# A change to a kernel

A Trainium2 kernel in raw Bass. Each change is traced through the code before it is run; then its result is given, and at the end why.

## The inputs

From the reference program:

~~~python
D_MODEL = 1024
BATCH = 1
SEQ = 256
DEPTH = 1
HEAD_DIM = 64
GRID_W = 64
NA_HEADS = 8
NA_KH_MAX = 8
NA_KW = 16
NA_QCB = NA_KW
NA_SPAN = 2 * NA_KW
SW_HEADS = 8
SW_KV_HEADS = 2
SW_WINDOW = 128
SW_BLOCK = 128
T5_BUCKETS = 32
T5_MAX_DIST = 128
FFN_HIDDEN = -(-8 * D_MODEL // (3 * 256)) * 256
A_W = NA_HEADS * HEAD_DIM
B_QW = SW_HEADS * HEAD_DIM
B_KVW = SW_KV_HEADS * HEAD_DIM
IN_WIDTHS = [A_W, A_W, A_W, B_QW, B_KVW, B_KVW, D_MODEL, D_MODEL]
IN_WIDTH = sum(IN_WIDTHS)
IN_SPLITS = list(np.cumsum(IN_WIDTHS)[:-1])
RMS_EPS = 1e-6
NEG_INF = -1e30
CHUNK = 64
MIX_WIDTH = D_MODEL
RET_WIDTH = MIX_WIDTH // 2
RWKV_WIDTH = MIX_WIDTH - RET_WIDTH
RET_HEADS = 4
RET_HEAD_DIM = RET_WIDTH // RET_HEADS
RWKV_HEAD_DIM = 64
RWKV_HEADS = RWKV_WIDTH // RWKV_HEAD_DIM
DECAY_LORA = 64
AAA_LORA = 64
GATE_LORA = 128
RWKV_COLS = 3 * RWKV_WIDTH + DECAY_LORA + AAA_LORA + GATE_LORA
IN_COLS = 4 * RET_WIDTH + RWKV_COLS
N_GROUPS = 4
EXPERTS_PER_GROUP = 8
TOP_K = 2
def setup_inputs(seed=0):
    out = dict(first_inputs(seed))
    for name, value in second_inputs(seed + 1).items():
        if name != "x":
            out[name + "_2"] = value
    return out
def setup_inputs(seed=0):
    import zlib
    import numpy as np
    out = dict(_drawn_inputs(seed))
    spreads = {}
    factors = {'q_norm_a': 3.502,
     'k_norm_a': 3.23,
     'q_norm_b': 4.144,
     'k_norm_b': 4.974,
     'sink_b': 6.514,
     't5_table': 3.097,
     'ret_gn_gain_2': 3.738,
     'rwkv_k_k_2': 3.939,
     'rwkv_gn_gain_2': 7.001,
     'norm2_gain_2': 2.877,
     'b_route_group_2': 8.0,
     'b_route_expert_2': 3.577,
     'final_norm_gain_2': 2.852}
    for name, (base, spread) in spreads.items():
        noise = np.random.default_rng([zlib.crc32(name.encode()), seed]).standard_normal(out[name].shape)
        drawn = base * np.exp(spread * noise) if base else spread * noise
        out[name] = __import__('jax').numpy.asarray(drawn.astype(out[name].dtype))
    for name, factor in factors.items():
        out[name] = (out[name] * factor).astype(out[name].dtype)
    return out
~~~

## The kernel

This version passes the check below. Parts that the changes do not touch are left out, as marked.

~~~python
from contextlib import ExitStack
import numpy as np
import concourse.bass as bass
from concourse import mybir
F32 = mybir.dt.float32
F32R = mybir.dt.float32r
I32 = mybir.dt.int32
ALU = mybir.AluOpType
ACT = mybir.ActivationFunctionType
AX = mybir.AxisListType.X
P = 128
T = 256
NT = T // P
D = 1024
# ... lines 15 to 17 left out
EPS = 1e-6
# ... lines 19 to 27 left out
RET_H, RET_D = 4, 128
# ... lines 29 to 33 left out
E = 32
EG = 4
CAP = 32
NG = E // EG
# ... lines 38 to 42 left out
QUAD = 2 * SLOT
NQ = 4
B0 = NSLOT * SLOT
def layout(*fields, base=0):
    at, out = base, {}
# ... lines 48 to 57 left out
LE = layout(("G", 256), ("Gw", 256), ("sg", 512), ("h", 512), ("GT", 256), ("gap", 256))
# ... lines 59 to 78 left out
ROWS = layout(("sink", 8), ("brt", 36), ("ret_gn", 512), ("rw_gn", 512))
def constants():
# ... lines 81 to 106 left out
    half = RET_D // 2
# ... lines 108 to 120 left out
def t5_one_hot():
    rel = np.arange(-(T - 1), T + 1)
    half, exact = 16, 8
# ... lines 124 to 275 left out
def build(nc, A, out):
# ... lines 277 to 284 left out
    MB = [b for b in range(8) if b not in last]
    MB += last
    with ExitStack() as ctx:
        def sb(name, shape, dt=F32):
            return ctx.enter_context(nc.sbuf_tensor(name, shape, dt))
        def sem(name):
            return ctx.enter_context(nc.semaphore(name))
# ... lines 292 to 301 left out
        xn = sb("xn", [P, NT, D])
# ... lines 303 to 311 left out
        st = sb("st", [P, 256])
        rt = sb("rt", [P, 1024])
        cnt = sb("cnt", [P, 2], I32)
        gain3 = sb("gain3", [P, DK])
        psum = ctx.enter_context(nc.psum_tensor("psum", [P, 8, 512], F32))
# ... lines 317 to 348 left out
        eps_col = st[:, 176:179]
# ... lines 350 to 386 left out
        quad = [piece(QUAD * n, EG, 4 * 512) for n in range(NQ)]
        quad = [[q[:, j] for j in range(EG)] for q in quad]
# ... lines 389 to 395 left out
        GT = area(LE, "GT", NT, P, of=spent)
        sg, hh = (spent[:, LE[n][0]:LE[n][1]] for n in ("sg", "h"))
        hhT = area(LE, "sg", 4, P, of=spent)
        final_gain = rows[:, ROWS["ret_gn"][0]:ROWS["ret_gn"][0] + D]
        dd = featL[:, 4:8, :].rearrange("p a b -> p (a b)").rearrange("p (n c) -> p n c", n=2)
        SPLIT = {2: (featL[:, 4:8, :].rearrange("p a b -> p (a b)"), spent[:, LE["sg"][0]:LE["h"][1]]),
                 3: (final_gain, late[:], spent[:, LE["GT"][0]:LE["gap"][1]])}
        def held(at, j, lo):
            if at < NQ + 2:
                return quad[at][j][:, lo:lo + 512]
# ... lines 406 to 419 left out
        e2, gp, w1, w2 = (rt[:, 598 + 2 * n:600 + 2 * n] for n in range(4))
# ... lines 421 to 431 left out
        down0_filled = sem("down0_filled")
# ... lines 433 to 445 left out
        rms_ready = sem("rms_ready")
# ... lines 447 to 476 left out
        count_ready = sem("count_ready")
        quad_in = [[sem(f"quad_in{n}_{k}") for k in range(4)] for n in range(NQ + 1)]
        quad_in.append([sem("x_place_in")])
        quad_in.append({j: sem(f"split_place_in{j}") for j in SPLIT})
        pieces_read = sem("pieces_read")
        onehot_ready = sem("onehot_ready")
        shares_ready = sem("shares_ready")
        at_copied = sem("at_copied")
        u_first = sem("u_first")
        y_first = sem("y_first")
        centre_ready = sem("centre_ready")
        merge_ready = sem("merge_ready")
        oh1_ready = sem("oh1_ready")
        gathered = sem("gathered")
        xg_ready = sem("xg_ready")
        silu_ready = sem("silu_ready")
# ... lines 493 to 499 stand in the diff
        d1_ready = sem("d1_ready")
        scattered = sem("scattered")
        shifted = sem("shifted")
        factor_ready = sem("factor_ready")
        out_ready = sem("out_ready")
        out_done = sem("out_done")
        rpb = A["rpb"]
        RPB = rpb.shape[1]
        rpb_copies = nc.dram_tensor("rpb_copies", (8, GRID_W, RPB), F32, kind="Internal").ap()
# ... lines 509 to 512 left out
        def unit(name, *parts):
            uname[name] = len(units)
            units.append(parts)
# ... lines 516 to 520 left out
        unit(("br", 0), (0, 4, D, kxn(A["w_branch_a"], 0, D)))
        unit(("br", 1), (0, 4, D, kxn(A["w_branch_b"], 0, D)))
# ... lines 523 to 527 left out
        for u in range(-(-FFK // 4)):
            kn = min(4, FFK - 4 * u)
            unit(("down", u), (0, kn, D, A["w_down"][512 * u:512 * u + kn * P, :].rearrange("(k p) n -> p k n", p=P)))
# ... lines 531 to 538 left out
        for n, parts in enumerate(units):
            loads_so_far[n % NSLOT] += 16 * len(parts)
            unit_level.append(loads_so_far[n % NSLOT])
# ... lines 542 to 556 left out
        last_fill[("down", 5)] = ("down", 1, 1)
# ... lines 558 to 563 left out
        def chunk(name, c, view, hi, last):
            chunk_of[name, c] = len(chunks)
            chunks.append((name, view, hi))
            chunk_last.append(last)
# ... lines 568 to 588 left out
        for n in range(FFK // 2):
            chunk(("down", n // 2), n % 2, lambda of, n=n: wview(("down", n // 2), 0, of)[:, 2 * (n % 2):2 * (n % 2) + 2, :],
                  ring[(FFK + n) % 4],
                  ("down", 1, 1) if n == FFK // 2 - 1 else None)
# ... lines 593 to 601 left out
        before, taken = [], {}
        for g, (_, _, hi) in enumerate(chunks):
            before.append(taken.get(hi))
# ... lines 605 to 633 left out
        def bank(*key):
            return psum[:, index[key] % 8, :]
# ... lines 636 to 638 left out
            def link(self, ins):
                ins.then_inc(self.sem, 1)
                self.n += 1
                self.eng.wait_ge(self.sem, self.n)
# ... lines 643 to 649 left out
        moe_w = {"gate": A["w_gate_2"], "up": A["w_up_2"], "down": A["w_down_2"]}
        QUADS_PER_GROUP = 6
        ALLQ = NG * QUADS_PER_GROUP
        PLACES = (2, 3, 1, 0)
        ONCE = (2, 1, 2, 2)
        FIRST = [(*PLACES, NQ, NQ + 1)] * 2 + [(PLACES[0], NQ + 2, *PLACES[1:], NQ)] * 2
        def once(r, pair, q, j):
            return isinstance(r, int) and isinstance(pair, int) and pair * 12 + q < NQ + ONCE[j]
        def quad_place(r, pair, q, j):
            if not isinstance(r, int):
                return PLACES[q % NQ]
            if once(r, pair, q, j):
# ... lines 662 to 667 stand in the diff
            return [quad[at][j][:, 512 * n:512 * n + 512] for n in range(4)] if (at, j) in SPACED else [quad[at][j]]
# ... lines 669 to 674 stand in the diff
                return 16 + more
            return pair * (3 * 16) + ((q - ONCE[j]) // NQ + 1) * 16 + more
        GATHERS = ((6, (0, 1)), (5, (2, 3)), (7, (4, 5, 6, 7)))
        GATHERED_AT = ((0, 0), (0, 2), (1, 0))
        def bc(ap, n):
            return ap.unsqueeze(len(ap.shape)).to_broadcast([*ap.shape, n])
        @block.sync
        def _(sp):
            for t in range(NT):
                nc.sync.dma_start(x[:, t, :], A["x"][t * P:(t + 1) * P, :]).then_inc(x_in[t], 16)
            for n, parts in enumerate(units):
                if n >= NSLOT:
                    old = names[n - NSLOT]
                    if old in last_fill:
                        wait_filled(sp, *last_fill[old])
                    else:
                        sp.wait_ge(down_read, 2 * old[1] + 2)
                if n == 0:
                    off, k, w, src = parts[0]
                    for h in range(2):
                        cols_ = slice(w // 2 * h, w // 2 * (h + 1))
                        nc.sync.dma_start(piece(off, k, w)[:, :, cols_], src[:, :, cols_]).then_inc((first_in, slot_in[0])[h], 16)
# ... lines 697 to 699 left out
            def load_quad(r, pair, q, read=None, pieces=range(4)):
                gp, q6 = q // QUADS_PER_GROUP, q % QUADS_PER_GROUP
                kind, half = ("gate", "up", "down")[q6 // 2], q6 % 2
                e0 = pair * (2 * EG) + gp * EG
                w = moe_w[kind][e0:e0 + EG] if isinstance(e0, int) else moe_w[kind][bass.ds(e0, EG)]
                w = w.rearrange("j (p k) n -> p j (k n)", p=P)
                for j in pieces:
                    assert not once(r, pair, q, j)
                    if once(r, pair, q - NQ, j):
                        sp.wait_ge(pieces_read, 4 * FIRST[j].index(quad_place(r, pair, q, j)) + (j + 1))
                    elif read is not None:
                        sp.wait_ge(pieces_read, read + (j + 1))
                    at = quad_place(r, pair, q, j)
                    nc.sync.dma_start(quad[at][j], w[:, j, 2048 * half:2048 * half + 2048]).then_inc(quad_in[at][j], 16)
            def first_load(at, j, *steps, lo=0, hi=4):
                q = FIRST[j].index(at)
                w = moe_w[("gate", "up", "down")[q // 2]][j].rearrange("(p k) n -> p (k n)", p=P)
                col = 2048 * (q % 2)
                for n, part in enumerate(first_parts(at, j)):
                    if lo <= n < hi:
                        if steps:
                            wait_filled(sp, *steps[n])
                        nc.sync.dma_start(part, w[:, col:col + part.shape[1]]).then_inc(quad_in[at][j], 16)
                    col += part.shape[1]
            def moe_stream(r, first):
                if first:
                    inv = lambda *names: [("inv", *name) for name in names]
                    wait_filled(sp, "ro", NT - 1)
                    first_load(2, 0, ("natl", "K", 1), ("natl", "V", 1), ("vraw", 1), *inv(("P2", 1)))
                    first_load(2, 1, *inv(("P2T", 1), ("X1", 1), ("P4", 1), ("P4T", 1)))
                    wait_emptied(sp, "mat", "Aak", 1)
                    first_load(NQ, 0, *inv(("T16T", 0), ("Z1", 0), ("Z1", 1), ("X4", 1)))
                    first_load(3, 3, ("mat", "Arb", 1), *inv(("Z2", 0), ("Z2", 1)), ("mT", 0, 0))
                    sp.wait_ge(mixed_ready, 1)
                    first_load(2, 2, ("Q", 0), ("Q", 1), ("gn", 0), ("gn", 1))
                    first_load(NQ, 1, *inv(("TT", 0), ("TT", 1)), ("WT", 0), ("WT", 1))
                    first_load(3, 2, ("mat", "Ark", 1), ("St", 1), ("U", 2, 1), ("mT", 1, 0))
                    sp.wait_ge(mixed_ready, NT)
                    wait_filled(sp, "U", NCH - 1, 1)
                    first_load(2, 3)
                    wait_filled(sp, "Y", 1, 1)
                    first_load(3, 0)
                    first_load(3, 1)
                    sp.wait_ge(mixed_ready, 2 * NT)
                    first_load(NQ, 2)
                    first_load(1, 2)
                    first_load(NQ + 2, 3, hi=2)
                    wait_filled(sp, "wo2", 0, 1)
# ... lines 748 to 750 left out
                    wait_filled(sp, "wo2", 1, 0)
                    first_load(1, 3)
                    first_load(0, 0)
                    wait_filled(sp, "wo2", 1, 1)
                    first_load(NQ + 2, 2)
                    first_load(NQ + 2, 3, lo=2)
                    first_load(0, 1)
                    first_load(0, 2)
                    wait_filled(sp, "logit", NT - 1)
                    first_load(NQ, 3)
                    sp.wait_ge(xn_ready, 2 * NT)
                    sp.wait_ge(scattered, 2 * NT)
                    first_load(NQ + 1, 0)
                    load_quad(0, 0, NQ + 1, pieces=(1,))
# ... lines 765 to 773 stand in the diff
                        load_quad(r, 0, q)
                    with sp.Fori(0, NG // 2 - 1) as pair:
                        for q in range(NQ, 12 + NQ):
                            load_quad(r, pair + q // 12, q % 12, r * (4 * ALLQ) + pair * 48 + 4 * (q - NQ))
                    for q in range(NQ, 12):
                        load_quad(r, NG // 2 - 1, q, r * (4 * ALLQ) + 4 * (ALLQ - 12 + q - NQ))
            moe_stream(0, True)
            sp.wait_ge(count_ready, 1)
            most = sp.value_load(cnt[0:1, 0:1], min_val=0, max_val=T)
            with sp.If(most > CAP):
                with sp.Fori(1, ROUNDS) as r:
                    with sp.If(most > r * CAP):
# ... lines 786 to 792 stand in the diff
        @block.gpsimd
        def _(pool):
            lo = COLS["norm3"][0]
            for a in range(8):
                nc.gpsimd.dma_start(gain3[16 * a:16 * a + 16, :],
                                    A["cols"][:, lo + a:lo + a + 1].rearrange("(b k) a -> b (k a)", k=DK),
                                    allow_slow_non_contiguous=True).then_inc(gain3_in, 16)
            pool.wait_ge(rpb_copied, 16)
            for h in range(8):
                for half in range(2):
                    src = bass.AP(tensor=rpb_copies.tensor, offset=h * GRID_W * RPB + (5 - half) * 31 + 15,
                                  ap=[[RPB - 1, GRID_W], [31, 6], [1, GRID_W]])
                    nc.gpsimd.dma_start(biasA[64 * half:64 * half + 64, h], src).then_inc(biasA_in, 16)
# ... lines 806 to 809 left out
            def link(ins):
                ins.then_inc(share_step, 1)
                steps[0] += 1
                pool.wait_ge(share_step, steps[0])
# ... lines 814 to 817 left out
            link(ptt(oh1, oh1, bc(w1, E), ALU.mult))
            link(ptt(oh2, oh2, bc(w2, E), ALU.mult))
            ptt(comb, oh1, oh2, ALU.add).then_inc(comb_ready, 1)
            pool.wait_ge(pieces_read, 8)
            nc.gpsimd.dma_start(final_gain, A["final_gain"].to_broadcast([P, D])).then_inc(gain_in, 16)
        @block.tensor
        def _(pe):
            begun = set()
            def begin(*key):
# ... lines 827 to 831 left out
                return psum[:, n % 8, :]
            def end(ins):
                ins.then_inc(filled, 1)
            mm, tr = nc.tensor.matmul, nc.tensor.transpose
            def mm_halves(o, lhs, rhs, start, stop):
                for r in (slice(0, 64), slice(64, 128)):
                    ins = mm(o[r], lhs[:, r], rhs, start=start, stop=stop, skip_group_check=True)
# ... lines 839 to 845 left out
            def norm_T():
                for t in range(NT):
                    for h in range(2):
                        transposes(("nt", 0, t, h), [xn[:, t, (4 * h + k) * P:(4 * h + k + 1) * P] for k in range(4)],
# ... lines 850 to 856 left out
            def spread(n):
                b = begin("rb", n)
                pe.wait_ge(diag_ready, n)
                end(mm(b[:, 0:T], con("ones"), diag.rearrange("p t q -> p (t q)"), start=True, stop=True))
            def mm3(o, lhs, rhs, start, stop):
                mm(o, lhs[0], rhs[0], start=start, stop=False, skip_group_check=True)
                mm(o, lhs[0], rhs[1], start=False, stop=False, skip_group_check=True)
                return mm(o, lhs[1], rhs[0], start=False, stop=stop, skip_group_check=True)
# ... lines 865 to 1033 left out
            for c in RW_ORDER:
# ... lines 1035 to 1040 left out
                if c == 0:
                    b = begin("ss")
                    pe.wait_ge(kk2_ready, 1)
                    for f in range(4):
                        ins = mm(b[32 * f:32 * f + 32, 0:T], con("same")[:, 0:P:4], kk2[:, f, :], start=True, stop=True,
                                 skip_group_check=True)
# ... lines 1047 to 1325 left out
            ybank = {(t, n): psum[:, MB[2 * t + n], :] for t in range(NT) for n in range(2)}
            wait_emptied(pe, "logit", 1)
            def busy(n):
                for _ in range(n):
                    mm(psum[:, MB[4], 0:P], ident, ident, start=True, stop=True)
            for t in range(NT):
                for n in range(2):
                    ins = mm(ybank[t, n], ident, x[:, t, 512 * n:512 * n + 512], start=True, stop=False, skip_group_check=True)
                    ins.then_inc(scattered, 1)
            b = begin("rank")
            pe.wait_ge(route_ready, 1)
            mm_halves(b[:, 0:E], con("before"), selr[:, 0, :], True, True)
            mm_halves(b[:, E:2 * E], con("ones"), selr[:, 0, :], True, False)
            end(mm_halves(b[:, E:2 * E], con("before"), selr[:, 1, :], False, True))
            b = begin("count")
            for t in range(NT):
                ins = mm_halves(b[:, 0:E], con("ones"), selr[:, t, :], t == 0, t == NT - 1)
# ... lines 1343 to 1349 stand in the diff
                def expert_ready(q, j):
                    pe.wait_ge(quad_in[place(q, j)][j], quad_level(r, pair, q, j))
                def gather(step):
                    bank_, ks = GATHERS[step]
                    b = psum[:, MB[bank_], :].rearrange("p (k s) -> p k s", k=4)
                    for k in ks:
                        for t in range(NT):
                            ins = mm(b[:, k - ks[0], :], xn[:, t, k * P:(k + 1) * P],
                                     G[:, t].rearrange("p e s -> p (e s)"), start=t == 0, stop=t == NT - 1)
# ... lines 1359 to 1362 left out
                for m in range(2):
                    for half in range(2):
                        if m == 0 and half == 1:
                            if isinstance(n, int) and n == 0:
                                wait_emptied(pe, "count")
                            gather(2)
                        q = 6 * gp + 2 * m + half
                        for k in range(4):
                            if m == 0 and (half, k) in GATHERED_AT:
                                pe.wait_ge(xg_ready, 3 * n + GATHERED_AT.index((half, k)) + 1)
                            for j in range(EG):
                                if k == 0:
                                    expert_ready(q, j)
                                ins = mm(psum[32 * j:32 * j + 32, MB[4 + m], :], xg[:, 4 * half + k, 32 * j:32 * j + 32],
                                         held(place(q, j), j, 512 * k), start=half == 0 and k == 0,
                                         stop=half == 1 and k == 3, skip_group_check=True)
                                if k == 3:
                                    ins.then_inc(pieces_read, 1)
                pe.wait_ge(shares_ready, n + 1)
                b = psum[:, MB[6], 0:2 * P].rearrange("p (t q) -> p t q", t=NT)
# ... lines 1383 to 1386 left out
                b = psum[:, MB[7], :].rearrange("p (k s) -> p k s", k=4)
# ... lines 1388 to 1391 left out
                def down(q, j, k, half):
                    at_ = 1024 * (k % 2) + 512 * half
                    return mm(psum[32 * j:32 * j + 32, MB[4 + half], :], hhT[:, k, 32 * j:32 * j + 32],
                              held(place(q, j), j, at_), start=k == 0, stop=k == 3, skip_group_check=True)
                q = 6 * gp + 4
                for k in range(2):
                    for half in range(2):
                        for j in range(EG):
                            if k == 0 and half == 0:
                                expert_ready(q, j)
                            ins = down(q, j, k, half)
# ... lines 1403 to 1408 stand in the diff
                            if k == 2 and half == 0:
                                expert_ready(q, j)
                            ins = down(q, j, k, half)
                            if k == 3 and half == 1:
                                ins.then_inc(pieces_read, 1)
                    if half == 0:
                        ins.then_inc(down0_filled, 1)
                pe.wait_ge(gt_ready, n + 1)
                for half in range(2):
                    pe.wait_ge((d0_ready, d1_ready)[half], n + 1)
# ... lines 1419 to 1431 stand in the diff
            most = pe.value_load(cnt[0:1, 0:1], min_val=0, max_val=T)
            with pe.If(most > CAP):
                with pe.Fori(1, ROUNDS) as r:
                    with pe.If(most > r * CAP):
                        moe_round(r)
        @block.scalar
        def _(act):
            a = Steps(act, act_step)
            fn = nc.scalar.activation
            empty = lambda ins, *key: a.empty("act", ins, *key)
            def squares(n, ready):
                fn(warm[:], eps_col[:, 0:1], ACT.Sqrt)
                for t in range(NT):
                    ready(t)
                    s = st[:, 2 * n + t:2 * n + t + 1]
                    a.link(fn(xn[:, t, :], x[:, t, :], ACT.Square, accum_out=s))
                    fn(s, s, ACT.Sqrt, scale=1.0 / D, bias=eps_col[:, 0:1]).then_inc(rms_ready, 1)
            n_roots = [0]
            def root(lo, n, d, k):
                n_roots[0] += 1
                act.wait_ge(var_ready, n_roots[0])
                s = st[:, lo:lo + n]
                fn(s, s, ACT.Sqrt, scale=1.0 / d, bias=eps_col[:, k:k + 1]).then_inc(root_ready, 1)
            def high_part(g, *also):
# ... lines 1456 to 1465 left out
                fn(high, view, ACT.Copy).then_inc(hi_ready, 1)
            def high_resid(n, j):
                wait_emptied(act, "nt", n, j)
                low, high = (ffn_v, ffn_parts[0]) if n == 1 else (featL, featR)
                fn(high[:, 2 * j:2 * j + 2, :], low[:, 2 * j:2 * j + 2, :], ACT.Copy).then_inc(feat_hi, 1)
            def spread(n):
                wait_filled(act, "rb", n)
                empty(fn(inv_rows, bank("rb", n)[:, 0:T], ACT.Copy), "rb", n)
            def high_features():
                for t in range(NT):
                    for h in range(2):
                        wait_emptied(act, "nt", 0, t, h)
                        fn(featR[:, 4 * h:4 * h + 4, t * P:(t + 1) * P],
                           featL[:, 4 * h:4 * h + 4, t * P:(t + 1) * P], ACT.Copy).then_inc(feat_hi, 1)
# ... lines 1480 to 1498 left out
            def qk_moved(*names):
                for name in names:
                    nk = 2 if name == "kb" else 4
                    for t in range(NT):
                        wait_filled(act, "qkT", name, t)
                        empty(fn(dsts[name][:, :, t * P:(t + 1) * P],
                                 bank("qkT", name, t)[:, 0:nk * P].rearrange("p (k q) -> p k q", k=nk),
                                 ACT.Copy, scale=colp(name)), "qkT", name, t)
            act.wait_ge(ident_in, 32)
            for n in range(9):
# ... lines 1509 to 1516 left out
                empty(fn(nat[:, :, lo:lo + 256], bank("p1", u, c).rearrange("p (t n) -> p t n", t=NT), ACT.Copy), "p1", u, c)
                if n == 5:
                    wait_filled(act, "t5")
                    empty(fn(tb_sb, bank("t5")[:, 0:REL], ACT.Copy), "t5")
# ... lines 1521 to 1524 left out
            def high_moved(*key):
                h, t = key[1:] if key[0] == "oT" else (key[2], key[1])
                wait_filled(act, *key)
                fn(featR[:, 4 * h:4 * h + 4, t * P:(t + 1) * P],
                   bank(*key).rearrange("p (k q) -> p k q", k=4), ACT.Copy).then_inc(feat_hi, 1)
# ... lines 1530 to 1585 left out
            for u in range(FFK // 2):
# ... lines 1587 to 1591 left out
                fn(hT_parts[0][:, 2 * u:2 * u + 2, :], hTl[:, 2 * u:2 * u + 2, :], ACT.Copy).then_inc(hT_hi, 1)
# ... lines 1593 to 1597 left out
            squares(2, lambda t: wait_emptied(act, "down", t, 1))
            high_part(first["rw", 3] + 2)
            for n, c in enumerate(RW_ORDER):
# ... lines 1601 to 1607 left out
                if c == 3:
# ... lines 1609 to 1615 left out
                    fn(kk2, kk, ACT.Square).then_inc(kk2_ready, 1)
# ... lines 1617 to 1619 left out
                if c == 1:
# ... lines 1621 to 1623 left out
                    fn(Eex, Le, ACT.Exp, scale=-DECAY).then_inc(decay_ready, 1)
# ... lines 1625 to 1639 left out
            for name, dst in (("q", rqT), ("k", rkT)):
                for t in range(NT):
                    wait_filled(act, "rT", name, t)
                    empty(fn(dst[:, :, t * P:(t + 1) * P], bank("rT", name, t).rearrange("p (k q) -> p k q", k=4), ACT.Copy),
# ... lines 1644 to 1646 left out
            def token_rows(w):
                for t in range(NT):
                    wait_filled(act, "natl", w, t)
                    empty(fn(natl[w][:, t, :], bank("natl", w, t), ACT.Copy), "natl", w, t)
            token_rows("A")
            for t in range(NT):
                wait_filled(act, "ro", t)
                empty(fn(xn[:, t, 0:512], bank("ro", t), ACT.Copy), "ro", t)
            for par in range(2):
                wait_filled(act, "mat", "AT", par)
                fn(o32T[:, :, 4 * par:4 * par + 4, :], bank("mat", "AT", par).rearrange("p (t i q) -> p t i q", t=NT, i=4),
                   ACT.Copy).then_inc(at_copied, 1)
            token_rows("K")
            dst = {"P2": P2, "P2T": P2T, "P4": P4, "P4T": P4T, "P8T": P8T, "T16T": TT, "T32T": TT, "TT": TT, "Z1": Z, "Z2": Z}
            for name, who in INVERSE:
                if who == "act":
                    for t in range(NT):
                        wait_filled(act, "inv", name, t)
                        empty(fn(dst[name][:, t].rearrange("p i q -> p (i q)"), bank("inv", name, t), ACT.Copy), "inv", name, t)
# ... lines 1666 to 1669 left out
                if name == "Z2":
                    high_moved("mT", 0, 0)
                    root(48, RET_H, RET_D, 1)
                    for t in range(NT):
                        wait_filled(act, "Q", t)
                        empty(fn(Qn[:, t, :], bank("Q", t), ACT.Copy), "Q", t)
                    for t in range(NT):
                        wait_filled(act, "gn", t)
                        empty(fn(gnat[:, t, :], bank("gn", t), ACT.Copy), "gn", t)
            for c in range(2):
                wait_filled(act, "WT", c)
                empty(fn(WT.rearrange("p i (t c q) -> p c t i q", t=NT, c=2)[:, c],
                         bank("WT", c).rearrange("p (t i q) -> p t i q", t=NT, i=4), ACT.Copy), "WT", c)
            def y_moved(t):
                for par in range(2):
                    wait_filled(act, "Y", t, par)
                    yv = ynat[:, t, :].rearrange("p (i a v) -> p i a v", i=4, a=2)[:, :, par, :]
                    empty(fn(yv, bank("Y", t, par)[:, 0:256].rearrange("p (i v) -> p i v", i=4), ACT.Copy), "Y", t, par)
            for c in range(NCH):
# ... lines 1689 to 1691 left out
                r = slice(64 * (c % 2), 64 * (c % 2) + 64)
                wait_filled(act, "U", c, 1)
                empty(fn(Un[r, c // 2, 1, :], bank("U", c, 1)[r, 0:256], ACT.Copy), "U", c, 1)
# ... lines 1695 to 1701 left out
            fn(warm[:], eps_col[:, 0:1], ACT.Sqrt)
            wait_emptied(act, "wo2", 1, 0)
            for t in range(NT):
                part = st[:, 14 + t:15 + t]
                a.link(fn(xn[:, t, 0:768], x[:, t, 0:768], ACT.Square, accum_out=part))
                a.link(fn(part, part, ACT.Identity, scale=1.0 / D, bias=eps_col[:, 0:1]))
            wait_emptied(act, "wo2", 1, 1)
            for t in range(NT):
                s = st[:, 6 + t:7 + t]
                a.link(fn(xn[:, t, 768:], x[:, t, 768:], ACT.Square, accum_out=s))
                fn(s, s, ACT.Sqrt, scale=1.0 / D, bias=st[:, 14 + t:15 + t]).then_inc(rms_ready, 1)
            for t in range(NT):
                wait_emptied(act, "logit", t)
                fn(xn[:, t, :].rearrange("p (k q) -> p k q", k=DK), x[:, t, :].rearrange("p (q k) -> p k q", k=DK), ACT.Copy,
                   scale=st[:, 6 + t:7 + t]).then_inc(xn_ready, 1)
            act.wait_ge(group_ready, 1)
            for t in range(NT):
                fn(e4[:, t, :], e4[:, t, :], ACT.Exp, accum_out=gp[:, t:t + 1]).then_inc(exp_ready, 1)
            act.wait_ge(e2_ready, 1)
            fn(e2, e2, ACT.Exp).then_inc(exp_ready, 1)
            def moe_group(r, pair, gp):
                n = r * NG + pair * 2 + gp
                base = r * (4 * ALLQ) + pair * 48 + gp * 24
                act.wait_ge(pieces_read, base + 8)
                fn(sg, psum[:, MB[4], :], ACT.Silu).then_inc(silu_ready, 1)
                act.wait_ge(hT_filled, n + 1)
                fn(hhT.rearrange("p k s -> p (k s)"), psum[:, MB[7], :], ACT.Copy).then_inc(hT_ready, 1)
                act.wait_ge(down0_filled, n + 1)
                fn(dd[:, 0, :], psum[:, MB[4], :], ACT.Copy).then_inc(d0_ready, 1)
            def moe_round(r):
                with act.Fori(0, NG // 2) as pair:
# ... lines 1733 to 1740 stand in the diff
                        moe_round(r)
# ... lines 1742 to 1758 stand in the diff
            link = v.link
            empty = lambda ins, *key: v.empty("dve", ins, *key)
            tt, ts, stt = nc.vector.tensor_tensor, nc.vector.tensor_scalar, nc.vector.scalar_tensor_tensor
            red = nc.vector.tensor_reduce
            roots = [0]
            def root(ins, ap, meanwhile=None):
                ins.then_inc(var_ready, 1)
                roots[0] += 1
                if meanwhile:
# ... lines 1768 to 1770 left out
            def inverse(n, t):
                dve.wait_ge(rms_ready, NT * n + t + 1)
                s = st[:, 2 * n + t:2 * n + t + 1]
                link(nc.vector.reciprocal(s, s))
                return s
            def norm():
                for t in range(NT):
                    ts(xn[:, t, :], x[:, t, :], inverse(0, t), None, ALU.mult).then_inc(xn_ready, 1)
            def diagonals(n):
                for t in range(NT):
                    ins = ts(diag[:, t, :], ident, inverse(n, t), None, ALU.mult)
# ... lines 1782 to 1789 left out
            def resid_low(n, j):
# ... lines 1791 to 1793 left out
                cols_ = slice(2 * j, 2 * j + 2)
                tt(low[:, cols_, :], v_[:, cols_, :], high[:, cols_, :].bitcast(F32), ALU.subtract).then_inc(feat_lo, 1)
# ... lines 1796 to 1820 left out
            for k, e in enumerate((EPS, 1e-5, 64e-5)):
                nc.vector.memset(eps_col[:, k:k + 1], e).then_inc(eps_ready, 1)
# ... lines 1823 to 1829 left out
            def softmax_in(i):
                br, t, g = i // 4, i // 2 % 2, i % 2
                for par in range(2):
# ... lines 1833 to 1840 left out
                    empty(stt(pr, bank("S", i, par).rearrange("p (a k) -> p a k", a=2), HD ** -0.5, b, ALU.mult, ALU.add),
# ... lines 1842 to 1849 left out
                    ts(m, m, -1.0, None, ALU.mult).then_inc(max_ready, 1)
            tmp = area(L1, "probT", 4, 512)[:, 0:2, :]
            for units_, (s_lo, s_n), lows in zip((((0, 0, 8), (1, 512, 8)), ((3, 1536, 8), (4, 2048, 2))), QK_SUMS, ((6, 7), ())):
                at = s_lo
# ... lines 1854 to 1971 left out
            for n in range(2):
                for t in range(NT):
                    wait_filled(dve, "down", t, n)
# ... lines 1975 to 2071 left out
            stt(centred, con("same"), -1.0 / 64, ident, ALU.mult, ALU.add).then_inc(centre_ready, 1)
# ... lines 2073 to 2152 left out
            def rw_scale(t):
# ... lines 2154 to 2159 left out
                tt(xn[:, t, 512:1024], y, bonus_v[:, t, :], ALU.add).then_inc(mixed_ready, 1)
# ... lines 2161 to 2202 left out
            for t in range(NT):
# ... lines 2204 to 2206 left out
                empty(stt(o, bank("logit", t)[:, 0:36], s, row("brt"), ALU.mult, ALU.add), "logit", t)
# ... lines 2208 to 2220 left out
            link(stt(flat5(lg), flat5(one1), 3 * NEG, flat5(lg), ALU.mult, ALU.add))
# ... lines 2222 to 2231 left out
            empty(stt(rank, bank("rank")[:, 0:NT * E].rearrange("p (t e) -> p t e", t=NT), CHOSEN, selr, ALU.add, ALU.mult), "rank")
            def one_hot(es):
                slots = con("slot").unsqueeze(1).unsqueeze(1).to_broadcast([P, NT, EG, CAP])
                tt(G, slots, rank[:, :, es].unsqueeze(3).to_broadcast([P, NT, EG, CAP]), ALU.is_equal).then_inc(onehot_ready, 1)
            one_hot(slice(0, EG))
            wait_filled(dve, "count")
            empty(red(rt[:, 606:607], bank("count")[:, 0:E], AX, ALU.max), "count")
            nc.vector.tensor_copy(cnt[:, 0:1], rt[:, 606:607]).then_inc(count_ready, 1)
            dve.wait_ge(exp_ready, 16 + NT + 1)
            link(stt(w1, e2, 1.0, gp, ALU.add, ALU.mult))
            nc.vector.reciprocal(w1, w1).then_inc(share_ready, 1)
            def moe_group(r, pair, gp_):
                n = r * NG + pair * 2 + gp_
                base = r * (4 * ALLQ) + pair * 48 + gp_ * 24
                e0 = pair * (2 * EG) + gp_ * EG
                es = slice(e0, e0 + EG) if isinstance(e0, int) else bass.ds(e0, EG)
                def gathered_part(step):
                    bank_, ks = GATHERS[step]
                    lo, nk = ks[0], len(ks)
                    dve.wait_ge(gathered, 3 * n + step + 1)
                    tt(xg[:, lo:lo + nk, :], psum[:, MB[bank_], 0:P * nk].rearrange("p (k s) -> p k s", k=nk),
                       bc(gain3[:, lo:lo + nk], P), ALU.mult).then_inc(xg_ready, 1)
                if not isinstance(n, int) or n:
                    one_hot(es)
                gathered_part(0)
                gathered_part(1)
                dve.wait_ge(onehot_ready, n + 1)
                dve.wait_ge(comb_ready, 1)
                tt(Gw, G, comb[:, :, es].unsqueeze(3).to_broadcast([P, NT, EG, CAP]), ALU.mult).then_inc(shares_ready, 1)
                gathered_part(2)
                dve.wait_ge(pieces_read, base + 16)
                dve.wait_ge(silu_ready, n + 1)
                rows4 = lambda ap: ap.rearrange("s (q k) -> s q k", k=4)
                tt(hh.rearrange("s (k q) -> s q k", k=4), rows4(sg), rows4(psum[:, MB[5], :]), ALU.mult).then_inc(h_ready, 1)
                dve.wait_ge(gt_filled, n + 1)
                dve.wait_ge(scattered, 4 * (n + 1))
                nc.vector.tensor_copy(GT.rearrange("p t q -> p (t q)"), psum[:, MB[6], 0:2 * P]).then_inc(gt_ready, 1)
                dve.wait_ge(pieces_read, base + 24)
                nc.vector.tensor_copy(dd[:, 1, :], psum[:, MB[5], :]).then_inc(d1_ready, 1)
            def moe_round(r):
# ... lines 2272 to 2284 stand in the diff
                        ts(rank, rank, -float(CAP), None, ALU.add).then_inc(shifted, 1)
                        dve.wait_ge(shifted, r)
                        nc.vector.memset(rt[:, 607:608], 0.0)
                        moe_round(r)
# ... lines 2289 to 2302 stand in the diff
    g = {k: np.asarray(v) for k, v in inputs.items()}
    pk = lambda a: np.ascontiguousarray(a.reshape(-1, P).T)
    two = lambda a: np.concatenate([a[0], a[0]])[:, None]
    arrays = {
        "x": g["x"][0],
        "cst": constants(),
        "onehot": t5_one_hot(),
        "cols": np.concatenate([
            pk(g["norm_mix"][0]), pk(g["norm_ffn"][0]), pk(g["norm1_gain_2"][0]), pk(g["norm2_gain_2"][0]),
# ... lines 2312 to 2316 left out
        "final_gain": g["final_norm_gain_2"][None, :],
# ... lines 2318 to 2328 left out
    A = {k: nc.dram_tensor(f"in_{k}", a.shape, F32, kind="ExternalInput").ap() for k, a in arrays.items()}
    out = nc.dram_tensor("out", (T, D), F32, kind="ExternalOutput").ap()
    build(nc, A, out)
    r = _run(nc, [{f"in_{k}": a for k, a in arrays.items()}], core_ids=[0])
    return r.results[0]["out"].reshape(1, T, D)
~~~

## The check

Each version is built for the chip and then run in the instruction-level simulator with its race detector on. The run must end, and the outputs must be finite and agree with the reference within bounds. A version can fail by a data race, a semaphore race, a deadlock, NaN or inf, wrong values, a read of memory that it has not written, or a refusal by the build. The simulator fills memory that was never written with NaN and refuses most reads of bytes that still belong to an earlier tile. The race detector takes semaphore waits and drains, with what follows from them, as order. Queue order serves between TensorE's matmuls and transposes, except in the row-tile case below; on another engine it does not order a compute instruction's write after an earlier compute instruction's read, whatever the distance. It also counts as data races, when nothing orders them, two engines on one PSUM bank and 32-partition quadrant, reads included; two matmuls from different row tiles of one tiling mode into one bank and quadrant; and two Pool instructions in which different Q7 cores both read or both write the same 16 partitions, the cores being counted from each operand's start partition. A wait on an engine's compute instruction covers its earlier compute instructions. Most reads of SBUF or PSUM bytes last written under another tensor's name are refused, padding included.

## Change 1, to the kernel above

~~~diff
--- before.py
+++ after.py
@@ -493,7 +493,10 @@
         h_ready = sem("h_ready")
         gt_filled = sem("gt_filled")
         gt_ready = sem("gt_ready")
-        squared = sem("squared")
+        tail_square = sem("tail_square")
+        tail_bias = sem("tail_bias")
+        tail_gained = sem("tail_gained")
+        out_ready_act = sem("out_ready_act")
         hT_filled = sem("hT_filled")
         hT_ready = sem("hT_ready")
         d0_ready = sem("d0_ready")
@@ -662,6 +665,7 @@
                 return FIRST[j][q]
             return PLACES[(q - ONCE[j]) % NQ]
         SPACED = ((2, 0), (2, 1), (2, 2), (NQ, 0), (NQ, 1), (3, 3), (3, 2))
+        LAST = (NG // 2 - 1, 2 * QUADS_PER_GROUP - 1)
         def first_parts(at, j):
             if at == NQ + 2:
                 return SPLIT[j]
@@ -669,6 +673,8 @@
         def quad_level(r, pair, q, j):
             more = 16 * (len(first_parts(quad_place(r, pair, q, j), j)) - 1)
             if not isinstance(r, int):
+                if PLACES[q % NQ] == quad_place(0, *LAST, j):
+                    more += 16
                 less = 16 if q % NQ >= NQ - ONCE[j] else 0
                 return r * (12 * 16) + pair * (3 * 16) + (q // NQ + 1) * 16 - less + more
             if once(r, pair, q, j):
@@ -765,9 +771,19 @@
                     load_quad(0, 0, NQ + 2, 8, pieces=(0, 2, 3, 1))
                     for q in range(NQ + 3, 12):
                         load_quad(0, 0, q, 4 * (q - NQ))
-                    with sp.Fori(1, NG // 2) as pair:
+                    with sp.Fori(1, NG // 2 - 1) as pair:
                         for q in range(12):
                             load_quad(0, pair, q, pair * 48 + 4 * (q - NQ))
+                    for q in range(11):
+                        load_quad(0, NG // 2 - 1, q, (NG // 2 - 1) * 48 + 4 * (q - NQ))
+                    w = moe_w["down"][E - EG:E].rearrange("j (p k) n -> p j (k n)", p=P)
+                    for k in (2, 3):
+                        for j in range(EG):
+                            if k == 2:
+                                sp.wait_ge(pieces_read, 4 * (ALLQ - 1 - NQ) + (j + 1))
+                            at = quad_place(0, *LAST, j)
+                            nc.sync.dma_start(quad[at][j][:, 1024 * (k - 2):1024 * (k - 1)],
+                                              w[:, j, 1024 * k:1024 * (k + 1)]).then_inc(quad_in[at][j], 16)
                 else:
                     sp.wait_ge(pieces_read, r * (4 * ALLQ))
                     for q in range(NQ):
@@ -786,7 +802,10 @@
                         moe_stream(r, False)
             for t in range(NT):
                 for n in range(2):
-                    sp.wait_ge(out_ready, 2 * t + n + 1)
+                    if t == NT - 1 and n == 1:
+                        sp.wait_ge(out_ready_act, 1)
+                    else:
+                        sp.wait_ge(out_ready, 2 * t + n + 1)
                     cols_ = slice(512 * n, 512 * n + 512)
                     nc.sync.dma_start(out[t * P:(t + 1) * P, cols_], xn[:, t, cols_]).then_inc(out_done, 16)
             sp.wait_ge(out_done, 16 * 2 * NT)
@@ -1343,7 +1362,7 @@
             end(ins)
             busy(3)
             wait_emptied(pe, "rank")
-            def moe_group(r, pair, gp):
+            def moe_group(r, pair, gp, final=False):
                 n = r * NG + pair * 2 + gp
                 base = r * (4 * ALLQ) + pair * 48 + gp * 24
                 place = lambda q, j: quad_place(r, pair, q, j)
@@ -1403,6 +1422,9 @@
                             if k == 1 and half == 1:
                                 ins.then_inc(pieces_read, 1)
                 q = 6 * gp + 5
+                if final:
+                    last_down(q, pair, down)
+                    return
                 for half in range(2):
                     for k in range(2, 4):
                         for j in range(EG):
@@ -1419,13 +1441,41 @@
                     for t in range(NT):
                         ins = mm(ybank[t, half], GT[:, t, :], dd[:, half, :], start=False, stop=False, skip_group_check=True)
                         ins.then_inc(scattered, 1)
+            def last_down(q, pair, down):
+                for k in (2, 3):
+                    if k == 2:
+                        for half in range(2):
+                            for j in range(EG):
+                                at = quad_place(0, pair, q, j)
+                                if half == 0:
+                                    pe.wait_ge(quad_in[at][j], quad_level(0, pair, q, j))
+                                down(q, j, k, half)
+                    else:
+                        for j in range(EG):
+                            at = quad_place(0, pair, q, j)
+                            pe.wait_ge(quad_in[at][j], quad_level(0, pair, q, j) + 16)
+                            for half in range(2):
+                                ins = down(q, j, k, half)
+                                if half == 0 and j == EG - 1:
+                                    ins.then_inc(down0_filled, 1)
+                            ins.then_inc(pieces_read, 1)
+                pe.wait_ge(gt_ready, NG)
+                for t in range(NT):
+                    for half in range(2):
+                        if t == 0:
+                            pe.wait_ge((d0_ready, d1_ready)[half], NG)
+                        ins = mm(ybank[t, half], GT[:, t, :], dd[:, half, :], start=False, stop=False, skip_group_check=True)
+                        ins.then_inc(scattered, 1)
             def moe_round(r):
                 if isinstance(r, int):
                     for gp in range(2):
                         moe_group(r, 0, gp)
-                with pe.Fori(1 if isinstance(r, int) else 0, NG // 2) as pair:
+                with pe.Fori(1 if isinstance(r, int) else 0, NG // 2 - 1 if isinstance(r, int) else NG // 2) as pair:
                     for gp in range(2):
                         moe_group(r, pair, gp)
+                if isinstance(r, int):
+                    for gp in range(2):
+                        moe_group(r, NG // 2 - 1, gp, final=gp == 1)
             pe.wait_ge(xn_ready, 2 * NT)
             moe_round(0)
             pe.wait_ge(count_ready, 1)
@@ -1733,8 +1783,8 @@
                     for gp in range(2):
                         moe_group(r, pair, gp)
             act.wait_ge(count_ready, 1)
+            most = act.value_load(cnt[0:1, 0:1], min_val=0, max_val=T)
             moe_round(0)
-            most = act.value_load(cnt[0:1, 0:1], min_val=0, max_val=T)
             with act.If(most > CAP):
                 with act.Fori(1, ROUNDS) as r:
                     with act.If(most > r * CAP):
@@ -1742,17 +1792,20 @@
                         act.wait_ge(scattered, r * (4 * NG) + (4 + 4 * NG))
                         fn(st[:, 12:13], eps_col[:, 0:1], ACT.Copy)
             fn(warm[:], eps_col[:, 0:1], ACT.Sqrt)
-            for n in range(2):
-                for t in range(NT):
-                    act.wait_ge(scattered, 4 * NG + (2 * n + t + 1))
+            for t in range(NT):
+                for n in range(2):
+                    act.wait_ge(scattered, 4 * NG + (2 * t + n + 1))
                     s, half = st[:, 8 + t:9 + t], st[:, 10 + t:11 + t]
-                    a.link(fn(xn[:, t, 512 * n:512 * n + 512], psum[:, MB[2 * t + n], :], ACT.Square,
-                              accum_out=s if n else half))
+                    ins = fn(x[:, t, 512 * n:512 * n + 512], psum[:, MB[2 * t + n], :], ACT.Square, accum_out=s if n else half)
                     if n == 0:
-                        fn(half, half, ACT.Identity, scale=1.0 / D, bias=eps_col[:, 0:1]).then_inc(squared, 1)
+                        ins.then_inc(tail_square, 1)
                     else:
-                        act.wait_ge(squared, t + 1)
+                        a.link(ins)
+                        act.wait_ge(tail_bias, t + 1)
                         fn(s, s, ACT.Sqrt, scale=1.0 / D, bias=half).then_inc(rms_ready, 1)
+            act.wait_ge(tail_gained, 1)
+            act.wait_ge(factor_ready, NT)
+            fn(xn[:, 1, 512:1024], xn[:, 1, 512:1024], ACT.Copy, scale=st[:, 9:10]).then_inc(out_ready_act, 1)
         @block.vector
         def _(dve):
             v = Steps(dve, dve_step)
@@ -2272,13 +2325,15 @@
                 if isinstance(r, int):
                     for g in range(2):
                         moe_group(r, 0, g)
+                    held_count.append(dve.value_load(cnt[0:1, 0:1], min_val=0, max_val=T))
                 with dve.Fori(1 if isinstance(r, int) else 0, NG // 2) as pair:
                     for g in range(2):
                         moe_group(r, pair, g)
+            held_count = []
             dve.wait_ge(gain3_in, 16 * 8)
+            dve.wait_ge(count_ready, 1)
             moe_round(0)
-            dve.wait_ge(count_ready, 1)
-            most = dve.value_load(cnt[0:1, 0:1], min_val=0, max_val=T)
+            most = held_count[0]
             with dve.If(most > CAP):
                 with dve.Fori(1, ROUNDS) as r:
                     with dve.If(most > r * CAP):
@@ -2289,14 +2344,33 @@
                         dve.wait_ge(scattered, r * (4 * NG) + (4 + 4 * NG))
                         nc.vector.memset(rt[:, 608:609], 0.0)
             dve.wait_ge(gain_in, 16)
-            for t in range(NT):
+            def gained(t, n):
+                dve.wait_ge(scattered, 4 * NG + (2 * t + n + 1))
+                cols_ = slice(512 * n, 512 * n + 512)
+                return tt(xn[:, t, cols_], psum[:, MB[2 * t + n], :], final_gain[:, cols_], ALU.mult)
+            def bias(t):
+                dve.wait_ge(tail_square, t + 1)
+                half = st[:, 10 + t:11 + t]
+                ts(half, half, 1.0 / D, EPS, ALU.mult, ALU.add).then_inc(tail_bias, 1)
+            def factor(t):
                 dve.wait_ge(rms_ready, NT * 4 + t + 1)
                 s = st[:, 8 + t:9 + t]
                 nc.vector.reciprocal(s, s).then_inc(factor_ready, 1)
                 dve.wait_ge(factor_ready, t + 1)
-                for n in range(2):
-                    cols_ = slice(512 * n, 512 * n + 512)
-                    stt(xn[:, t, cols_], psum[:, MB[2 * t + n], :], s, final_gain[:, cols_], ALU.mult, ALU.mult).then_inc(out_ready, 1)
+            def scaled(t, n):
+                y = xn[:, t, 512 * n:512 * n + 512]
+                ts(y, y, st[:, 8 + t:9 + t], None, ALU.mult).then_inc(out_ready, 1)
+            link(gained(0, 0))
+            bias(0)
+            link(gained(0, 1))
+            link(gained(1, 0))
+            factor(0)
+            scaled(0, 0)
+            bias(1)
+            gained(1, 1).then_inc(tail_gained, 1)
+            scaled(0, 1)
+            factor(1)
+            scaled(1, 0)
 def kernel(**inputs):
     import concourse.bacc as _bacc
     from concourse.bass_utils import run_bass_kernel_spmd as _run
~~~

### Trace

1. Hunks, in order.
 - Semaphores: `squared` goes; `tail_square`, `tail_bias`, `tail_gained`, `out_ready_act` arrive.
 - `LAST` = (3, 11), since NG = 8. `quad_level` for dynamic r gains 16 at the place that holds LAST.
 - Sync queue: the pair loop stops at 3. Pair 3 is unrolled for q 0..10, and q = 11 becomes two column halves per j, both incrementing `quad_in[at][j]`.
 - Sync output: tile (1,1) waits on `out_ready_act`.
 - TensorE: `final` flag, `last_down`, pair 3 unrolled; the final scatter runs t outer, half inner.
 - ScalarE: `value_load` moves ahead of `moe_round(0)`. The tail Square writes x instead of xn and runs t outer. A last Copy scales xn[1, 512:].
 - VectorE: `count_ready` wait and `value_load` move earlier. The tail becomes `gained`, `bias`, `factor`, `scaled`.

2. Places of the last quad. `once(0, 3, 11, j)` asks 36 + 11 = 47 < 4 + ONCE[j], which is false. The place is PLACES[(11 - ONCE[j]) % 4]: for j = 0, 2, 3 that is PLACES[1] = 3, and for j = 1 it is PLACES[2] = 1. Static levels without `more` are 3*48 + ((11-2)//4 + 1)*16 = 192 for j = 0 and 144 + ((11-1)//4 + 1)*16 = 192 for j = 1. The split adds one extra 16 at that place, and `quad_level` for dynamic r adds exactly that 16 under `PLACES[q % NQ] == quad_place(0, *LAST, j)`. The later rounds' counts agree.

3. Overwrite guard of the last quad. It replaces q = 7 of pair 3. The old wait was pair*48 + 4*(11-4) + j+1 = 172 + j+1. The new one is 4*(48 - 1 - 4) + j+1 = 4*43 + j+1 = 172 + j+1. They are the same, and the k = 3 half follows the same wait on the same issuing queue. Closed.

4. Can the wait for the first half be met by the second half's increments? Sync issues k = 2 for j = 0..3, then k = 3 for j = 0..3, with no wait between halves, all on `.then_inc(quad_in[at][j], 16)`. TensorE waits for `quad_level(0, pair, q, j)`, then for that plus 16. The Trainium skill's DMA page says that two DMAs in flight on one semaphore let the later one's early engine completions fill the count, and that completion is not FIFO per issuing engine. The lower wait, at 192 + more, can therefore pass before the k = 2 half has fully landed. Elsewhere a split is waited for at its whole total, or, as in `(first_in, slot_in[0])[h]`, has two semaphores. This is a real hazard. Whether the check reports it depends on how its detector orders completions of one queue's DMAs, which the printed text does not settle.

5. `last_down` counts. In the k = 3 pass, `pieces_read` gets one increment per j after half 1, so 4, as in the ordinary path. `down0_filled` gets one, at j = 3 half 0; by then every half-0 matmul into MB[4] has been issued, and matmuls complete in program order. ScalarE reads MB[4] while TensorE writes j = 3 half 1 into MB[5], a different bank. VectorE reads MB[5] after `pieces_read` base + 24, the last increment. `start=k == 0`, `stop=k == 3` still give each column tile one opening and one closing. Closed.

6. Final scatter. `scattered` starts with 4 increments from the identity matmuls, and 7 groups bring it to 32. The final group gives (0,0) → 33, (0,1) → 34, (1,0) → 35, (1,1) → 36. Both readers use 4*NG + 2t+n+1, which matches the t-outer order. The waits on `d0_ready` and `d1_ready` at t = 0 cover t = 1. Does anything hang? `gt_ready` NG is the n + 1 of group 7. No.

7. Tail on ScalarE: `fn(x[:, t, ...], psum[:, MB[2 * t + n], :], ACT.Square, ...)` overwrites x. Its earlier readers include the TensorE identity matmuls, ahead of the 33rd `scattered`, and the normalising Copy on ScalarE itself, covered by `xn_ready`, which TensorE awaits before the round. That is ordered through `scattered`. The accumulators st[:, 8..11] are written there before use.

8. Do ScalarE and VectorE touch one PSUM bank without order? For (0,0), ScalarE does `act.wait_ge(scattered, 33)` and then Square reads psum[:, MB[0], :] on 128 partitions. VectorE does `dve.wait_ge(scattered, 33)` and then `gained(0, 0)` reads the same bank and all quadrants. The first cross wait in VectorE's tail, `tail_square` in `bias(0)`, comes after `link(gained(0, 0))`. ScalarE's first wait on VectorE's tail is `tail_bias`, reached after its (0,1) Square has been issued. So nothing orders Square(0,0) against gained(0,0).

9. The same for the others. For (0,1), VectorE has `tail_square` ≥ 1, which covers Square(0,0) only; ScalarE issues Square(0,1) before waiting for `tail_bias` 1. Unordered. For (1,0), gained precedes `factor(0)`, whose `rms_ready` wait comes later; Square(1,0) follows `tail_bias` ≥ 1, which does not cover gained(1,0). Unordered. For (1,1), `bias(1)` covers only Square(1,0), so it is unordered too. The removed version had VectorE wait for `rms_ready` after both of a tile's Squares. The skill's PSUM page says ScalarE-read with VectorE-read of one bank and quadrant raises a collision, and the check counts reads included.

10. Remaining places. `gained` has one PSUM input and one SBUF input, which is legal. xn is overwritten by VectorE after the last gathers, ordered by `scattered`. In `bias`, ts rewrites `half` after `tail_square`, and ScalarE reads it after `tail_bias`. `factor(1)` is followed by the Copy of (1,1), which waits for `tail_gained` and `factor_ready` ≥ 2. `scaled` needs its gained values: (0,0), (0,1) and (1,0) are linked. `out_ready` reaches 3, for 1, 2, 3, in the order (0,0), (0,1), (1,0). These match the Sync waits.

11. Early `value_load` on ScalarE and VectorE: each follows `count_ready` ≥ 1, so cnt is written. VectorE's comes after the pair-0 groups, and the register is used after the loop. The builder's treatment of its lifetime is not shown.

12. Weighing. Two hazards stand: the shared semaphore of step 4, which comes earlier in the run but depends on how the detector treats one queue, and the unordered ScalarE and VectorE reads of the four y banks in steps 8 and 9, which the check names outright and which no schedule orders. The expected failure is a PSUM bank data race in the tail, with a semaphore race on `quad_in` the next candidate.

Verdict before the run: it fails with a data race (chance of passing: 4 in 100).

### Result

The version failed with a semaphore race.

~~~text
SemaphoreRace: PE (I-7429) waits for semaphore $173 quad_in3_0 >= 192, which can be met by SP (I-656) (incremented it to 192) and also by SP (I-663) (incremented it to 208): on hardware the wait may pass after either.
~~~

## Trying a fix

Step 4 found this fault: PE's 192 on `quad_in3_0` awaits I-656, the k = 2 half, while I-663, the k = 3 half, may fill it. The halves need separate semaphores. Steps 8 and 9 found the hidden PSUM races; each `gained` needs its own Square's completion.

~~~diff
--- before.py
+++ after.py
@@ -674,6 +674,4 @@
             more = 16 * (len(first_parts(quad_place(r, pair, q, j), j)) - 1)
             if not isinstance(r, int):
-                if PLACES[q % NQ] == quad_place(0, *LAST, j):
-                    more += 16
                 less = 16 if q % NQ >= NQ - ONCE[j] else 0
                 return r * (12 * 16) + pair * (3 * 16) + (q // NQ + 1) * 16 - less + more
@@ -784,5 +782,5 @@
                             at = quad_place(0, *LAST, j)
                             nc.sync.dma_start(quad[at][j][:, 1024 * (k - 2):1024 * (k - 1)],
-                                              w[:, j, 1024 * k:1024 * (k + 1)]).then_inc(quad_in[at][j], 16)
+                                              w[:, j, 1024 * k:1024 * (k + 1)]).then_inc(quad_in[at if k == 2 else NQ][j], 16)
                 else:
                     sp.wait_ge(pieces_read, r * (4 * ALLQ))
@@ -1453,6 +1451,5 @@
                     else:
                         for j in range(EG):
-                            at = quad_place(0, pair, q, j)
-                            pe.wait_ge(quad_in[at][j], quad_level(0, pair, q, j) + 16)
+                            pe.wait_ge(quad_in[NQ][j], 16 * (len(first_parts(NQ, j)) + 1))
                             for half in range(2):
                                 ins = down(q, j, k, half)
@@ -1798,8 +1795,7 @@
                     s, half = st[:, 8 + t:9 + t], st[:, 10 + t:11 + t]
                     ins = fn(x[:, t, 512 * n:512 * n + 512], psum[:, MB[2 * t + n], :], ACT.Square, accum_out=s if n else half)
-                    if n == 0:
-                        ins.then_inc(tail_square, 1)
-                    else:
-                        a.link(ins)
+                    ins.then_inc(tail_square, 1)
+                    if n == 1:
+                        act.wait_ge(tail_square, 2 * t + 2)
                         act.wait_ge(tail_bias, t + 1)
                         fn(s, s, ACT.Sqrt, scale=1.0 / D, bias=half).then_inc(rms_ready, 1)
@@ -2347,8 +2343,9 @@
             def gained(t, n):
                 dve.wait_ge(scattered, 4 * NG + (2 * t + n + 1))
+                dve.wait_ge(tail_square, 2 * t + n + 1)
                 cols_ = slice(512 * n, 512 * n + 512)
                 return tt(xn[:, t, cols_], psum[:, MB[2 * t + n], :], final_gain[:, cols_], ALU.mult)
             def bias(t):
-                dve.wait_ge(tail_square, t + 1)
+                dve.wait_ge(tail_square, 2 * t + 1)
                 half = st[:, 10 + t:11 + t]
                 ts(half, half, 1.0 / D, EPS, ALU.mult, ALU.add).then_inc(tail_bias, 1)
~~~

The k = 3 halves count on `quad_in[NQ][j]`, whose first loads TensorE has awaited in full before the `pieces_read` counts that release them; `quad_in[at][j]` returns to one increment per quad. `tail_square` now counts four Squares, and each `gained` follows its own. ScalarE reaches every Square that VectorE awaits, so no cycle arises. The main risks are a miscounted level in a left-out line and a further fault in the unrolled loops or early register loads. Chance of passing: 80 in 100.

The patched version passed the check.

The run confirms that the patched version, not run on a chip, passes. The `quad_in` patch cures the reported fault. The tail waits cure the race argued in steps 8 and 9 but give up the overlap of Square and `gained` on one bank; no message named that race, and neither part was tested alone. "`quad_in[at][j]` returns to one increment per quad" is false of places in `SPACED`: places (3, 2) and (3, 3) are first filled in four parts.

## Why change 1 failed

Where a wait counts a DMA's increment, an increment that it does not count is harmless only if it is ordered after that wait, or after the increments that the wait counted. The second half's increment is ordered after neither: between the `k == 2` and `k == 3` loads Sync waits only on `pieces_read`, for TensorE's reads of the quad being replaced. Before the change one `load_quad` filled this place, and the next load there had to wait for TensorE's reads of it, which follow TensorE's wait.

A chip could be harmed. The Trainium skill's DMA page reports stale partitions measured on trn2 when two DMAs in flight share one semaphore. The `down` matmuls at k = 2 could then read old weights; this kernel's own stale read is not run.

The trace in hindsight. Step 4 reached the reported wait and cited the right rule, then said the detector's view of one queue's completions "the printed text does not settle". The check's text points to the answer: it takes "semaphore waits and drains, with what follows from them, as order", and says that "Queue order serves between TensorE's matmuls and transposes, except in the row-tile case below". Nothing printed there orders the completions of two DMAs from Sync.

Step 12 went wrong with it: it noted this hazard "comes earlier in the run" yet ranked the tail first.

Steps 8 and 9 hold on the code: Square and `gained` read one bank with no order between them. No message confirms that. The first run reported the semaphore race only, and the patched version already orders the two reads, so its pass cannot settle what the check would have said. The numbers in steps 2, 3 and 6 recount correctly.

To carry over. When a change splits one DMA load into two on the same semaphore, look for a wait on the intermediate count while both can be in flight; issue order on one queue does not make that count mean the first half has landed.
